# A change to a kernel

A Trainium2 kernel in Tile for eight cores. Each change is traced through the code before it is run; then its result is given, and at the end why.

## The inputs

From the reference program:

~~~python
D_MODEL = 1024
BATCH = 1
SEQ = 1024
DEPTH = 2
D_MIX = D_MODEL
CONV_WIDTH = D_MIX // 4
CONV_GROUPS = 4
CONV_K = 31
MLA_HEADS = 8
MLA_NOPE = 64
MLA_ROPE = 32
MLA_QK = MLA_NOPE + MLA_ROPE
MLA_V = 64
MLA_WIDTH = MLA_HEADS * MLA_V
Q_LORA = 768
KV_LORA = 256
ROPE_THETA = 10000.0
Q_BLOCK = 128
SG_WIDTH = D_MIX - CONV_WIDTH - MLA_WIDTH
SG_HEADS = 4
SG_HEAD_DIM = SG_WIDTH // SG_HEADS
SG_CHUNK = 128
IN_SIZES = (CONV_WIDTH, CONV_WIDTH, CONV_WIDTH,
            Q_LORA, KV_LORA, MLA_ROPE, MLA_WIDTH,
            SG_WIDTH, SG_WIDTH, SG_WIDTH)
IN_COLS = 3 * CONV_WIDTH + Q_LORA + KV_LORA + MLA_ROPE + MLA_WIDTH + 3 * SG_WIDTH
EPS = 1e-6
kernel_name = 'hybrid_conv_mla_sgu_parallel_heads'
_drawn_inputs = setup_float32
def setup_float32(seed: int = 0) -> dict:
    key = jax.random.key(0)
    ks = jax.random.split(key, 24)
    f32 = jnp.float32
    def nrm(k, shape, scale):
        return jax.random.normal(k, shape, f32) * scale
    def gain(k, shape):
        return 1.0 + 0.02 * jax.random.normal(k, shape, f32)
    L = DEPTH
    return {
        'x': jax.random.normal(ks[0], (BATCH, SEQ, D_MODEL), f32),
        'norm_g': gain(ks[1], (L, D_MODEL)),
        'w_in': nrm(ks[2], (L, D_MODEL, IN_COLS), D_MODEL ** -0.5),
        'conv_w': nrm(ks[3], (L, CONV_K, CONV_WIDTH), CONV_K ** -0.5),
        'conv_b': nrm(ks[4], (L, CONV_WIDTH), 0.01),
        'conv_ln_g': gain(ks[5], (L, CONV_WIDTH)),
        'conv_ln_b': nrm(ks[6], (L, CONV_WIDTH), 0.01),
        'conv_pw_w': nrm(ks[7], (L, CONV_WIDTH, CONV_WIDTH), CONV_WIDTH ** -0.5),
        'conv_pw_b': nrm(ks[8], (L, CONV_WIDTH), 0.01),
        'q_norm_g': gain(ks[9], (L, Q_LORA)),
        'w_uq': nrm(ks[10], (L, Q_LORA, MLA_HEADS * MLA_QK), Q_LORA ** -0.5),
        'kv_norm_g': gain(ks[11], (L, KV_LORA)),
        'w_ukv': nrm(ks[12], (L, KV_LORA, MLA_HEADS * (MLA_NOPE + MLA_V)), KV_LORA ** -0.5),
        'qk_q_g': gain(ks[13], (L, MLA_QK)),
        'qk_k_g': gain(ks[14], (L, MLA_QK)),
        'sg_ln_g': gain(ks[15], (L, SG_WIDTH)),
        'sg_ln_b': nrm(ks[16], (L, SG_WIDTH), 0.01),
        'sg_w': nrm(ks[17], (L, SG_HEADS, SG_CHUNK, SG_CHUNK), SG_CHUNK ** -0.5),
        'sg_b': 1.0 + nrm(ks[18], (L, SG_HEADS, SG_CHUNK), 0.1),
        'branch_norm_g': gain(ks[19], (L, D_MIX)),
        'w_out': nrm(ks[20], (L, D_MIX, D_MODEL), D_MIX ** -0.5),
    }
def setup_float32(seed=0):
    import zlib
    import numpy as np
    out = dict(_drawn_inputs(seed))
    spreads = {}
    factors = {'conv_b': 5.094,
     'conv_ln_g': 4.318,
     'conv_ln_b': 8.0,
     'conv_pw_b': 5.572,
     'q_norm_g': 4.163,
     'qk_q_g': 4.172,
     'qk_k_g': 4.588,
     'sg_ln_g': 8.0,
     'sg_ln_b': 27.406,
     'branch_norm_g': 2.699}
    for name, (base, spread) in spreads.items():
        noise = np.random.default_rng([zlib.crc32(name.encode()), seed]).standard_normal(out[name].shape)
        drawn = base * np.exp(spread * noise) if base else spread * noise
        out[name] = __import__('jax').numpy.asarray(drawn.astype(out[name].dtype))
    for name, factor in factors.items():
        out[name] = (out[name] * factor).astype(out[name].dtype)
    return out
def setup_inputs():
    return {k: jnp.asarray(v).astype(jnp.bfloat16) for k, v in setup_float32(0).items()}
~~~

## The kernel

This version passes the check below. Parts that the changes do not touch are left out, as marked.

~~~python
import math
import numpy as np
import ml_dtypes
from concourse import mybir
import concourse.bass as bass
from concourse.replica_groups import get_dma_mask_from_physical, logical_to_physical_core_id
from concourse.libnrt import PhysicalAddress
BF = mybir.dt.bfloat16
HF = mybir.dt.float16
F32 = mybir.dt.float32
AF = mybir.ActivationFunctionType
ALU = mybir.AluOpType
AX = mybir.AxisListType
# ... lines 14 to 16 left out
T = 128
# ... lines 18 to 20 left out
def _tables():
# ... lines 22 to 24 left out
    cs = np.concatenate([np.cos(ang), np.sin(ang)], axis=1).astype(np.float32)
    ident = np.eye(128, dtype=np.float32)
    i = np.arange(128)
    mq = np.where(i[None, :] <= i[:, None], 0.0, NEG)
    mk = np.where(i[:, None] <= i[None, :], 0.0, NEG)
    tri = (i[:, None] <= i[None, :]).astype(np.float32)
    cb = np.concatenate([ident, mq, mk, tri], axis=1).astype(ml_dtypes.bfloat16)
    blk = np.zeros((4, 256), np.float32)
# ... lines 33 to 41 stand in the diff
    blk_d = nc.inline_tensor(blk_np, name="const_blk")
    pid_sp = nc.sync.partition_id()
    pid_v = nc.vector.partition_id()
    import contextlib
    with contextlib.ExitStack() as es:
        cp = es.enter_context(tc.sbuf_pool(name="const", bufs=1))
        wp = es.enter_context(tc.sbuf_pool(name="wts", bufs=1))
        ap = es.enter_context(tc.sbuf_pool(name="act", bufs=1))
        sp = es.enter_context(tc.sbuf_pool(name="small", bufs=2))
        pp = es.enter_context(tc.psum_pool(name="ps", bufs=1))
        _n = [0]
        def ps(tag, shape=(128, 512), dt=F32):
            _n[0] += 1
            return pp.tile(list(shape), dt, tag=tag, bufs=1 if tag == "PV" else 2, name=f"{tag}{_n[0]}")
        def fl(lane, shape=(128, 512), dt=F32):
            _n[0] += 1
            return pp.tile(list(shape), dt, tag=f"fl{lane}" if lane < 2 else "tp", bufs=1, name=f"fl{_n[0]}")
        def tp(shape=(128, 1024), dt=HF):
            _n[0] += 1
            return pp.tile(list(shape), dt, tag="tp", bufs=1, name=f"tp{_n[0]}")
        def sm(n=1, dt=F32):
            _n[0] += 1
            return sp.tile([128, n], dt, bufs=1, name=f"sm{_n[0]}")
        x_sb = ap.tile([128, 1024], BF, tag="xbf", name="x_in")
# ... lines 66 to 71 left out
        last, gate = [], [None]
        DATA = mybir.DependencyInfo(mybir.DependencyClass.Sync, mybir.DependencyReason.DATA)
        def wload(out, in_):
# ... lines 75 to 77 left out
            if gate[0] is not None:
                tc.add_manual_dep(d.ins, gate[0].ins.name, DATA, reason="gate")
# ... lines 80 to 90 left out
        def load(l, *names):
            w = W[l]
            for nm in names:
                if nm == "kv":
                    w["kv"] = win(l, "wkv", 1536, 288)
                elif nm.startswith("cq"):
                    w[nm] = win(l, "w" + nm, 768 + 256 * int(nm[2]), 256)
                elif nm == "ukv":
                    w["ukv"] = wp.tile([128, 2, 1024], BF, tag="wukv", name=f"wukv_{l}")
                    wload(w["ukv"][:], ins["w_ukv"][l].rearrange("(k p) n -> p k n", p=128))
                elif nm == "uq":
                    w["uq"] = wp.tile([128, 6, 768], BF, tag="wuq", name=f"wuq_{l}")
                    for s in range(2):
                        wload(w["uq"][:, :, 384 * s:384 * s + 384],
                              ins["w_uq"][l, :, 384 * s:384 * s + 384].rearrange("(k p) n -> p k n", p=128))
                elif nm == "pw":
                    w["pw"] = wp.tile([128, 2, 256], BF, tag="wpw", name=f"wpw_{l}")
                    wload(w["pw"][:], ins["conv_pw_w"][l].rearrange("(k p) n -> p k n", p=128))
                elif nm == "out":
                    w["out"] = wp.tile([128, 8, 1024], BF, tag="wout", name=f"wout_{l}")
                    for k0, k1 in ((0, 2), (6, 8), (2, 4), (4, 6)):
                        wload(w["out"][:, k0:k1], ins["w_out"][l, k0 * 128:k1 * 128].rearrange("(k p) n -> p k n", p=128))
                else:
                    c0, n, sp_ = {"aag": (0, 512, 2), "uv": (2336, 512, 2), "zc": (512, 256, 1), "zs": (2848, 256, 1),
                                  "zm": (1824, 512, 2)}[nm]
                    w[nm] = win(l, "w" + nm, c0, n, sp_)
# ... lines 117 to 135 left out
        for j, nm in enumerate(("qk_q_g", "qk_k_g")):
# ... lines 137 to 144 left out
        for j, nm in enumerate(("sg_ln_g", "sg_ln_b")):
            nc.sync.dma_start(out=sgl[:, j], in_=ins[nm][:, :].unsqueeze(0).to_broadcast([128, 2, 256]))
        cbias = cp.tile([1, 2, 2, 256], BF, name="cbias")
        for j, nm in enumerate(("conv_b", "conv_pw_b")):
            nc.sync.dma_start(out=cbias[:, j], in_=ins[nm][:, :].unsqueeze(0))
        S.preload_act_table_set("natural_log_exp_and_others")
        idh = cp.tile([128, 128], HF, name="idh")
        V.tensor_copy(idh[:], ident)
        eps = cp.tile([128, 1], F32, name="eps")
# ... lines 154 to 162 left out
        qsc = [cp.tile([128, 1], F32, name=f"qsc{l}") for l in range(2)]
        gbc = [cp.tile([128, 16, 128], HF, name=f"gbc{l}") for l in range(2)]
        wT = cp.tile([128, 8, 128], BF, name="wT")
# ... lines 166 to 198 left out
        def prep_w(lane):
            wt = fl(lane, (128, 8, 128), BF)
            for h in range(8):
                PE.transpose(wt[:, h, :], sgw[:, h, :], ident)
            V.tensor_tensor(out=wT[:], in0=wt[:], in1=tri.unsqueeze(1).to_broadcast([128, 8, 128]), op=ALU.mult)
        def diag_tt(l, c, k0, k1, eng):
            sc = glc[:, 62 * l:62 * l + 62].rearrange("p (k c) -> p c k", c=2)[:, c, k0:k1]
            return eng.tensor_tensor(out=diags[l][:, c, k0:k1, :], in0=ident.unsqueeze(1).to_broadcast([128, k1 - k0, 128]),
                              in1=sc.unsqueeze(2).to_broadcast([128, k1 - k0, 128]), op=ALU.mult)
        def rs(in_, n, scale, outs_):
            L = sm(n)
            S.activation(L[:], in_, AF.Ln, bias=eps[:], scale=scale)
            res = []
            for m, b in outs_:
                o = sm(n)
                if b is None:
                    S.activation(o[:], L[:], AF.Exp, scale=m)
                else:
                    S.activation(o[:], L[:], AF.Exp, scale=m, bias=b)
                res.append(o)
            return L, res
# ... lines 220 to 231 stand in the diff
        V.memset(qsrc[96:128], 0.0)
        V.memset(kvsrc[96:128, :, 0:128], 0.0)
        V.memset(kvsrc[96:97, :, 0:128], 1.0)
        def spin(n):
            d = ps("S", (128, 512))
            for _ in range(n):
                PE.matmul(d[:, 0:128], ones[:], ones[:], start=True, stop=True)
        def a2a(dst, src, stream, pat="R p S f -> S p R f", rep=False):
            with tc.collective(replica_groups=GROUPS, shared_outs=[dst], sems=1, stream=stream) as cc:
                (recv,) = cc.sems
                kw = {"repeat": pat} if rep else {"rearrange": pat}
                inc = cc.remote_dma_broadcast_einops(dst, src, remote_sem=recv, **kw)
                cc.wait_inc(recv, inc, acquire=[dst])
                return cc.last_trigger
        ORD = mybir.DependencyInfo(mybir.DependencyClass.NoSync, mybir.DependencyReason.DATA)
        def pool_after(insts, trig):
            for x in insts:
                tc.add_manual_dep(x.ins, trig.ins.name, ORD, reason="pool order")
        pool_jobs = []
        class St:
# ... lines 252 to 308 stand in the diff
                G.memset(hs[:], 0.0)
                G.tensor_copy(out=hs[:, :, 0:30], in_=z.ub[:, :, 128:158])
# ... lines 311 to 316 stand in the diff
                    for c in range(2):
                        for k in range(0, 31, 4):
                            a.append(diag_tt(1, c, k, min(k + 4, 31), G))
                    pool_after(a, z.htrig)
# ... lines 321 to 465 stand in the diff
            for n in range(2):
                for k in range(4 * n, 4 * n + 4):
                    PE.transpose(xt[:, k, :], x_cur[:, k * 128:(k + 1) * 128], ident if l == 0 else idh)
                V.tensor_tensor(out=hT[:, 4 * n:4 * n + 4], in0=xt[:, 4 * n:4 * n + 4],
                                in1=tok_bc(gla[:, 4 * n:4 * n + 4], 4, 128) if l == 0 else gbc[l][:, 4 * n:4 * n + 4],
                                op=ALU.mult)
            L = sm()
            S.activation(L[:], ssx[:], AF.Ln, bias=eps[:], scale=1.0 / 1024)
            S.activation(rstd[:], L[:], AF.Exp, scale=-0.5)
            S.activation(rstd2[:], L[:], AF.Exp, scale=-1.0)
            V.tensor_scalar(out=nhL[:], in0=L[:], scalar1=-0.5, scalar2=None, op0=ALU.mult)
# ... lines 477 to 483 stand in the diff
                    PE.matmul(pk[:, c * 128:(c + 1) * 128], w["kv"][:, k, c * 128:(c + 1) * 128], hT[:, k, :],
                              start=(k == 0), stop=(k == 7))
            for k in range(8):
                PE.matmul(pk[:, 256:288], hT[:, k, :], w["kv"][:, k, 256:288], start=(k == 0), stop=(k == 7))
            ckg = ap.tile([128, 2, 128], HF, tag="ckg", name=f"ckg{l}")
            cks = ap.tile([128, 2, 128], HF, tag="cks", name=f"cks{l}")
            krss, krj = sm(), sm(32)
            kr, krt, krr = sm(32), sm(32), sm(32)
            V.tensor_tensor(out=ckg[:], in0=pk[:, 0:256].rearrange("p (a b)->p a b", a=2),
                            in1=tok_bc(gla[:, 28 + 2 * l:30 + 2 * l], 2, 128), op=ALU.mult)
            S.activation(cks[:].rearrange("p a b -> p (a b)"), pk[:, 0:256], AF.Square, scale=1.0 / 16)
            S.activation(krr[:], pk[:, 256:288], AF.Copy)
            S.activation(krj[:], krr[:], AF.Square, accum_out=krss[:])
            def kr_ev(E):
                V.tensor_tensor(out=krb[:], in0=krss[:], in1=rstd2[:], op=ALU.mult)
                E.tensor_tensor(out=krt[:, 0:16], in0=krr[:, 16:32], in1=rt[l][:, 3, 0:16], op=ALU.mult)
                E.tensor_tensor(out=krt[:, 16:32], in0=krr[:, 0:16], in1=rt[l][:, 3, 16:32], op=ALU.mult)
# ... lines 501 to 504 left out
                pq = ps("T", (128, 3, 128))
# ... lines 506 to 523 left out
            pkn = ps("S", (128, 8, 64))
            pv = ps("S", (128, 8, 64))
            uk = w["ukv"][:].rearrange("p k (h d) -> p k h d", h=8)
            Lkv, lnskv, skv, skv2 = sm(), sm(), sm(), sm()
# ... lines 528 to 540 left out
            def k_b():
                V.tensor_scalar(out=ssk[:], in0=kss[:], scalar1=skv2[:], scalar2=krb[:], op0=ALU.mult, op1=ALU.add)
                _, f_ = rs(ssk[:], 8, 1.0 / 96, [(-0.5, lnskv[:]), (-0.5, nhL[:])])
# ... lines 544 to 549 left out
            def k_t():
                ptk = tp((128, 8, 128))
                for h in range(8):
                    PE.transpose(ptk[0:96, h, :], kf[:, h, :], idh)
                return ptk
            kvd = ap.tile([128, 8, 256], HF, tag="kvd", name=f"kvd{l}")
            G.memset(kvd[:, :, 192:193], 1.0)
            lnsq, Lq, sq2 = sm(), sm(), sm()
            def q_s():
                for k in range(6):
                    PE.matmul(pk[:, 401:402], cqs[:, k, :], ones[:, 0:1], start=(k == 0), stop=(k == 5))
                S.activation(Lq[:], pk[:, 401:402], AF.Ln, bias=eps[:], scale=rstd2[:])
                V.tensor_scalar(out=lnsq[:], in0=Lq[:], scalar1=-0.5, scalar2=nhL[:], op0=ALU.mult, op1=ALU.add)
                S.activation(sq2[:], lnsq[:], AF.Exp, scale=2.0)
# ... lines 564 to 568 left out
            k_s()
            kr_ev(V if l == 0 else G)
            cq_mm(1)
            k_b()
            sq1 = cq_ev(1)
# ... lines 574 to 580 stand in the diff
            qss = sm(8)
            pqs = []
            def hb(t, a, b):
                return t[:, a:b].unsqueeze(1).to_broadcast([128, 4, b - a])
            def q_mm(i):
                pq = ps("T", (128, 4, 96))
                for k in range(6):
                    PE.matmul(pq[:], cqg[:, k, :], w["uq"][:, k, 384 * i:384 * i + 384], start=(k == 0), stop=(k == 5))
                pqs.append(pq)
            def q_sq(i):
                qsq = ap.tile([128, 4, 96], F32, tag="qsq", bufs=2, name=f"qsq{l}{i}")
                S.activation(qsq[:], pqs[i][:], AF.Square, scale=96.0 ** -0.5)
                V.tensor_reduce(out=qss[:, 4 * i:4 * i + 4], in_=qsq[:], axis=AX.X, op=ALU.add)
            def q_n():
                _, (fq,) = rs(qss[:], 8, sq2[:], [(-0.5, lnsq[:])])
                for i in range(2):
                    sl = slice(4 * i, 4 * i + 4)
                    V.tensor_tensor(out=qf[:, sl], in0=pqs[i][:], in1=tok_bc(fq[:, sl], 4, 96), op=ALU.mult)
            def q_r(i, E):
                sl = slice(4 * i, 4 * i + 4)
                E.tensor_tensor(out=t2[:, sl, 0:16], in0=qf[:, sl, 80:96], in1=hb(rtb[l][:, 1, :], 0, 16), op=ALU.mult)
                E.tensor_tensor(out=t2[:, sl, 16:32], in0=qf[:, sl, 64:80], in1=hb(rtb[l][:, 1, :], 16, 32), op=ALU.mult)
                E.tensor_tensor(out=qf[:, sl, 64:96], in0=qf[:, sl, 64:96], in1=hb(rtb[l][:, 0, :], 0, 32), op=ALU.mult)
# ... lines 604 to 677 stand in the diff
                        o = st[:, (j - 4 * t) * 128:(j - 4 * t + 1) * 128]
# ... lines 679 to 716 stand in the diff
            ssm = sm()
            S.activation(junk[:, 512:1024], ym[:], AF.Square, accum_out=ssm[:])
            _, (r_m,) = rs(ssm[:], 1, 1.0 / 512, [(-0.5, None)])
            pym = tp((128, 8, 128))
            for c in range(4):
                PE.transpose(pym[:, c, :], ym[:, c * 128:(c + 1) * 128], idh)
            V.tensor_tensor(out=z.yT[:, 2:6], in0=pym[:, 0:4], in1=gbc[l][:, 10:14], op=ALU.mult)
            xn = ap.tile([128, 1024], HF if l == 0 else BF, tag="xf" if l == 0 else "xbf", name=f"xn{l}")
            for n in range(2):
                po = ps("S")
                for j, k in enumerate(range(2, 6)):
                    PE.matmul(po[:], z.yT[:, k, :], w["out"][:, k, n * 512:(n + 1) * 512], start=(j == 0), stop=(j == 3))
# ... lines 729 to 738 stand in the diff
            prep_a()
            prep_c()
            prep_r(0)
# ... lines 742 to 749 stand in the diff
            for arm in tc.SwitchCoreId([ET.Pool], n=256):
                r = arm.logical % 8
                base = arm.logical - r
                phys = [logical_to_physical_core_id(base + i, arm.node_id_4) for i in range(8)]
                masks = [get_dma_mask_from_physical(p, phys[0]) for p in phys]
                pa = PhysicalAddress.from_phys(phys[0], node_id=arm.node_id_4)
                for n in range(2):
                    cc.remote_dma(xg[n][:, r, :], xo[:, n * 512:(n + 1) * 512], remote_sem=cc.sems[n], pid=pa.pnc,
# ... lines 758 to 762 left out
~~~

## The check

Each version is built for the chip and then run in the instruction-level simulator with its race detector on. The run must end, and the outputs must be finite and agree with the reference within bounds. A version can fail by a data race, a semaphore race, a deadlock, NaN or inf, wrong values, a read of memory that it has not written, or a refusal by the build. The simulator fills memory that was never written with NaN and refuses most reads of bytes that still belong to an earlier tile. Tile gives a tile its slot at its first write; tiles of one tag take their slots in the order in which the code first writes them, while other ready work may be reordered; a deadlock over slots is found when the kernel is built.

## Change 1, to the kernel above

~~~diff
--- before.py
+++ after.py
@@ -33,9 +33,76 @@
     for g in range(4):
         blk[g, g * 64:(g + 1) * 64] = 1.0
     return cs, cb, blk.astype(ml_dtypes.bfloat16)
+class Clock:
+    def __init__(self):
+        self.reset()
+    def reset(self):
+        self.free, self.cur, self.eng = {"P": 0.0, "V": 0.0, "A": 0.0}, 0.0, None
+    def use(self, eng, cost):
+        hop = 0.0 if self.eng in (None, "P") and eng == "P" else (0.1 if eng == self.eng else 0.2)
+        self.cur = max(self.free[eng], self.cur + hop) + cost
+        self.free[eng], self.eng = self.cur, eng
+class Timed:
+    def __init__(self, eng, key, clock):
+        self._e, self._k, self._c = eng, key, clock
+    def __getattr__(self, name):
+        f = getattr(self._e, name)
+        if name in ("dma_start", "preload_act_table_set", "partition_id"):
+            return f
+        def call(*a, **k):
+            r = f(*a, **k)
+            o = k.get("out", a[0] if a else None)
+            if name in ("tensor_reduce", "bn_stats"):
+                o = k.get("in_", a[1] if len(a) > 1 else o)
+            n = 1
+            for d in o.shape[1:]:
+                n *= d
+            self._c.use(self._k, {"P": 0.02 + 0.00045 * n, "V": 0.08 + 0.00104 * n, "A": 0.09 + 0.00083 * n}[self._k])
+            return r
+        return call
+class Plan:
+    def __init__(self, clock):
+        self.c, self.ev, self.jobs = clock, {}, []
+    def start(self, lane, bonus=0.0, first=0.0):
+        j = [list(lane), None, None, None, first, bonus]
+        self.jobs.append(j)
+        self._next(j)
+    def mark(self, name, delay=0.0):
+        self.ev[name] = self.c.cur + delay
+    def _next(self, j):
+        while True:
+            if j[1] is None:
+                if not j[0]:
+                    self.jobs.remove(j)
+                    return
+                j[3], j[1] = j[0].pop(0)
+            try:
+                d = next(j[1])
+                j[2] = (d,) if isinstance(d, str) else d
+                return
+            except StopIteration:
+                self.ev[j[3]] = self.c.cur
+                j[1] = None
+    def run(self, until=None):
+        while self.jobs and (until is None or until not in self.ev):
+            best = None
+            for j in self.jobs:
+                eng, deps = j[2][0], j[2][1:]
+                if any(d not in self.ev for d in deps):
+                    continue
+                rdy = max([j[4]] + [self.ev[d] for d in deps]) + 0.2
+                t = max(self.c.free[eng], rdy)
+                key = t - j[5]
+                if best is None or key < best[0]:
+                    best = (key, j, rdy)
+            _, j, rdy = best
+            self.c.cur, self.c.eng = rdy, None
+            self._next(j)
+            j[4] = self.c.cur
 def kernel(tc, ins, outs):
     nc = tc.nc
-    V, S, G, PE = nc.vector, nc.scalar, nc.gpsimd, nc.tensor
+    plan_clock = Clock()
+    V, S, G, PE = Timed(nc.vector, "V", plan_clock), Timed(nc.scalar, "A", plan_clock), nc.gpsimd, Timed(nc.tensor, "P", plan_clock)
     cs_np, cb_np, blk_np = _tables()
     cs_d = nc.inline_tensor(cs_np, name="rope_cs")
     cb_d = nc.inline_tensor(cb_np, name="const_bf")
@@ -220,12 +287,12 @@
         def sigm(in_, n, scale, lane):
             _n[0] += 1
             e = ap.tile([128, n], F32, tag=f"sg{n}_{lane}", name=f"sg{_n[0]}")
+            yield "A"
             S.activation(e[:], in_, AF.Exp, scale=scale)
-            yield
+            yield "A"
             S.activation(e[:], e[:], AF.Ln, bias=1.0)
-            yield
+            yield "A"
             S.activation(e[:], e[:], AF.Exp, scale=-1.0)
-            yield
             return e
         kvsrc = ap.tile([128, 8, 192], HF, name="kvsrc")
         qsrc = ap.tile([128, 8, 128], HF, name="qsrc")
@@ -252,57 +319,33 @@
             pass
         def tok_bc(ap_, n, m):
             return ap_.unsqueeze(2).to_broadcast([128, n, m])
-        class Lanes:
-            def __init__(self, n=3):
-                self.pending, self.active, self.done, self.pos = [[] for _ in range(n)], [None] * n, set(), 0
-            def add(self, lane, name, gen, start=0):
-                self.pending[lane].append((name, gen, start))
-            def tick(self, n=1, lanes=(0, 1, 2)):
-                for _ in range(n):
-                    for i in lanes:
-                        if self.active[i] is None and self.pending[i] and self.pending[i][0][2] <= self.pos:
-                            name, gen, _s = self.pending[i].pop(0)
-                            self.active[i] = (name, gen(i))
-                        if self.active[i] is not None:
-                            try:
-                                next(self.active[i][1])
-                            except StopIteration:
-                                self.done.add(self.active[i][0])
-                                self.active[i] = None
-            def until(self, *names):
-                while not all(n in self.done for n in names):
-                    yield
-            def finish(self):
-                self.pos = 1000
-                while any(self.pending) or any(a is not None for a in self.active):
-                    self.tick()
-        def layer(l, x_cur, plan):
+        def layer(l, x_cur, lanes):
             w = W[l]
             z = St()
-            bg = Lanes()
-            tick = bg.tick
+            plan = Plan(plan_clock)
             hT = ap.tile([128, 8, 128], HF, tag="hT", name=f"hT{l}")
             junk = ap.tile([128, 1024], BF, tag="junk", name=f"junk{l}")
             z.yT = ap.tile([128, 8, 128], HF, tag="yT", name=f"yT{l}")
             z.xp = ap.tile([128, 1024], F32, tag="xp", name=f"xp{l}")
             rstd, rstd2, nhL, nrstd = sm(), sm(), sm(), sm()
             def proj(p, nm, c0=0, step=2):
-                n = w[nm].shape[2]
                 for k in range(8):
+                    if k % step == 0:
+                        yield ("P", "w:" + nm)
+                    n = w[nm].shape[2]
                     PE.matmul(p[:, c0:c0 + n], hT[:, k, :], w[nm][:, k, :], start=(k == 0), stop=(k == 7))
-                    if k % step == step - 1:
-                        yield
             def f_aag(i):
                 pa = fl(i)
                 yield from proj(pa, "aag")
                 sa = yield from sigm(pa[:, 256:512], 256, nrstd[:], i)
+                yield "V"
                 u = ap.tile([128, 256], HF, tag="u", name=f"u{l}")
                 V.scalar_tensor_tensor(out=u[:], in0=pa[:, 0:256], scalar=rstd[:], in1=sa[:], op0=ALU.mult, op1=ALU.mult)
-                yield
+                yield "P"
                 put = fl(i, (128, 8, 128), HF)
                 for c in range(2):
                     PE.transpose(put[:, c, :], u[:, c * 128:(c + 1) * 128], idh)
-                yield
+                yield "V"
                 z.ub = ap.tile([128, 2, 160], HF, tag="ub", name=f"ub{l}")
                 V.tensor_copy(z.ub[:, :, 30:158], put[:, 0:2, :])
                 hs = ap.tile([128, 2, 32], HF, tag="hs", name=f"hs{l}")
@@ -311,6 +354,7 @@
                 z.hd = ap.tile([128, 9, 64], HF, tag="hd", name=f"hd{l}")
                 G.memset(z.hd[:, 0, :], 0.0)
                 z.htrig = a2a(z.hd[:, 1:9, :], hs[:].rearrange("p a b -> p (a b)"), f"h{l}", pat="R p f -> S p R f", rep=True)
+                plan.mark("halo", 2.8)
                 if l == 0:
                     a = [bc_in(0, 1)]
                     a += [bc_in(1, 1), bc_in(1, 0)] + prep_r(1)
@@ -321,145 +365,157 @@
             def f_uv(i):
                 puv = fl(i)
                 yield from proj(puv, "uv")
+                yield "A"
                 gsq = ap.tile([128, 512], F32, tag="gsq", name=f"gsq{l}")
                 S.activation(gsq[:], puv[:], AF.Square, scale=rstd[:])
-                yield
+                yield "V"
                 V.tensor_scalar(out=gsq[:], in0=gsq[:], scalar1=2 * 0.7978845608 * 0.044715, scalar2=2 * 0.7978845608,
                                 op0=ALU.mult, op1=ALU.add)
+                yield "V"
                 V.scalar_tensor_tensor(out=gsq[:], in0=puv[:], scalar=rstd[:], in1=gsq[:], op0=ALU.mult, op1=ALU.mult)
-                yield
                 sg = yield from sigm(gsq[:], 512, -1.0, i)
+                yield "V"
                 z.gu = ap.tile([128, 512], F32, tag="gu", name=f"gu{l}")
                 V.scalar_tensor_tensor(out=z.gu[:, 256:512], in0=puv[:, 256:512], scalar=rstd[:], in1=sg[:, 256:512],
                                        op0=ALU.mult, op1=ALU.mult)
+                yield "V"
                 bn, mv = sm(6), sm(2)
                 V.bn_stats(bn[:], z.gu[:, 256:512])
+                yield "V"
                 V.bn_aggr(mv[:], bn[:])
-                yield
-                _, (rsg,) = rs(mv[:, 1:2], 1, 1.0, [(-0.5, None)])
+                yield "A"
+                L_ = sm()
+                S.activation(L_[:], mv[:, 1:2], AF.Ln, bias=eps[:])
+                yield "A"
+                rsg = sm()
+                S.activation(rsg[:], L_[:], AF.Exp, scale=-0.5)
+                yield "V"
                 V.scalar_tensor_tensor(out=z.gu[:, 0:256], in0=puv[:, 0:256], scalar=rstd[:], in1=sg[:, 0:256],
                                        op0=ALU.mult, op1=ALU.mult)
-                yield
+                yield "V"
                 z.vn = ap.tile([128, 256], HF, tag="vn", name=f"vn{l}")
                 V.tensor_scalar(out=z.vn[:], in0=z.gu[:, 256:512], scalar1=mv[:, 0:1], scalar2=rsg[:],
                                 op0=ALU.subtract, op1=ALU.mult)
-                yield
+                yield "V"
                 V.tensor_tensor(out=z.vn[:], in0=z.vn[:], in1=sgl[:, 0, l], op=ALU.mult)
+                yield "V"
                 V.tensor_tensor(out=z.vn[:], in0=z.vn[:], in1=sgl[:, 1, l], op=ALU.add)
             def f_zz(i):
                 pz = fl(i)
                 yield from proj(pz, "zc", 0, 4)
                 yield from proj(pz, "zs", 256, 4)
                 sz = yield from sigm(pz[:], 512, nrstd[:], i)
+                yield "V"
                 z.gz = ap.tile([128, 512], HF, tag="gz", name=f"gz{l}")
                 V.scalar_tensor_tensor(out=z.gz[:], in0=pz[:], scalar=rstd[:], in1=sz[:], op0=ALU.mult, op1=ALU.mult)
             def f_zm(i):
                 pzm = fl(i)
                 yield from proj(pzm, "zm")
                 szm = yield from sigm(pzm[:], 512, nrstd[:], i)
+                yield "V"
                 z.gm = ap.tile([128, 512], HF, tag="gm", name=f"gm{l}")
                 V.scalar_tensor_tensor(out=z.gm[:], in0=pzm[:], scalar=rstd[:], in1=szm[:], op0=ALU.mult, op1=ALU.mult)
+            def norm_rows(y, n, j0, tag):
+                yield "A"
+                ss, L_, r_ = sm(), sm(), sm()
+                S.activation(junk[:, j0:j0 + n], y[:], AF.Square, accum_out=ss[:])
+                yield "A"
+                S.activation(L_[:], ss[:], AF.Ln, bias=eps[:], scale=1.0 / n)
+                yield "A"
+                S.activation(r_[:], L_[:], AF.Exp, scale=-0.5)
+                yield "V"
+                yn = ap.tile([128, n], HF, tag=tag, name=f"{tag}{l}")
+                V.tensor_scalar(out=yn[:], in0=y[:], scalar1=r_[:], scalar2=None, op0=ALU.mult)
+                return yn
             def f_mix(i):
-                yield from bg.until("uv", "zz")
+                yield ("V", "uv", "zz")
                 V.tensor_tensor(out=z.gu[:, 0:256], in0=z.gu[:, 0:256], in1=z.gz[:, 256:512], op=ALU.mult)
+                yield ("P", "wT")
                 pmx = fl(i)
                 PE.matmul(pmx[:, 0:256], sgb[:, l, :], blk[:, :], start=True, stop=False)
                 for h in range(4):
                     PE.matmul(pmx[:, h * 64:(h + 1) * 64], wT[:, 4 * l + h, :], z.vn[:, h * 64:(h + 1) * 64], start=False, stop=(h == 3))
-                yield
-                yield
+                yield "V"
                 ys = ap.tile([128, 256], F32, tag="ys", name=f"ys{l}")
                 V.tensor_tensor(out=ys[:], in0=z.gu[:, 0:256], in1=pmx[:, 0:256], op=ALU.mult)
-                yield
-                sss = sm()
-                S.activation(junk[:, 0:256], ys[:], AF.Square, accum_out=sss[:])
-                yield
-                _, (r_s,) = rs(sss[:], 1, 1.0 / 256, [(-0.5, None)])
-                yield
-                ysn = ap.tile([128, 256], HF, tag="ysn", name=f"ysn{l}")
-                V.tensor_scalar(out=ysn[:], in0=ys[:], scalar1=r_s[:], scalar2=None, op0=ALU.mult)
-                yield
+                ysn = yield from norm_rows(ys, 256, 0, "ysn")
+                yield "P"
                 pys = fl(i, (128, 8, 128), HF)
                 for c in range(2):
                     PE.transpose(pys[:, c, :], ysn[:, c * 128:(c + 1) * 128], idh)
-                yield
+                yield "V"
                 V.tensor_tensor(out=z.yT[:, 6:8], in0=pys[:, 0:2], in1=gbc[l][:, 14:16], op=ALU.mult)
             def f_conv(i):
+                yield ("V", "halo")
                 V.tensor_copy(z.ub[:, :, 0:30],
                               z.hd[:, bass.ds(pid_v, 1), :].rearrange("p o (a b) -> p (o a) b", a=2)[:, :, 0:30])
-                yield
                 dg = diags[l]
                 pcv = fl(i)
                 for c in range(2):
                     o = pcv[:, c * 128:(c + 1) * 128]
                     for k in range(31):
+                        if k % 8 == 0:
+                            yield "P"
                         PE.matmul(o, z.ub[:, c, k:k + 128], dg[:, c, k, :], start=(k == 0), stop=False)
-                        if k % 16 == 15:
-                            yield
                     PE.matmul(o, ones[0:1, :], cbias[:, 0, l, c * 128:(c + 1) * 128], start=False, stop=True)
-                    yield
                 bn2, mv2 = sm(6), sm(2)
+                yield "V"
                 V.bn_stats(bn2[:], pcv[:, 0:256])
+                yield "V"
                 V.bn_aggr(mv2[:], bn2[:])
-                yield
-                _, (rcl,) = rs(mv2[:, 1:2], 1, 1.0, [(-0.5, None)])
-                yield
+                yield "A"
+                L_, rcl = sm(), sm()
+                S.activation(L_[:], mv2[:, 1:2], AF.Ln, bias=eps[:])
+                yield "A"
+                S.activation(rcl[:], L_[:], AF.Exp, scale=-0.5)
+                yield "V"
                 cn = ap.tile([128, 256], HF, tag="cn", name=f"cn{l}")
                 V.tensor_scalar(out=cn[:], in0=pcv[:, 0:256], scalar1=mv2[:, 0:1], scalar2=rcl[:],
                                 op0=ALU.subtract, op1=ALU.mult)
-                yield
+                yield "P"
                 pct = fl(i, (128, 8, 128), HF)
                 for c in range(2):
                     PE.transpose(pct[:, c, :], cn[:, c * 128:(c + 1) * 128], idh)
-                yield
+                yield "V"
                 cl = ap.tile([128, 2, 128], F32, tag="cl", name=f"cl{l}")
                 for c in range(2):
                     V.tensor_scalar(out=cl[:, c, :], in0=pct[:, c, :], scalar1=glb[:, 16 + 2 * l + c:17 + 2 * l + c],
                                     scalar2=glb[:, 20 + 2 * l + c:21 + 2 * l + c], op0=ALU.mult, op1=ALU.add)
-                yield
                 clf = cl[:].rearrange("p a b -> p (a b)")
                 scl = yield from sigm(clf, 256, -1.0, i)
+                yield "V"
                 csl = ap.tile([128, 2, 128], HF, tag="csl", name=f"csl{l}")
                 V.tensor_tensor(out=csl[:].rearrange("p a b -> p (a b)"), in0=clf, in1=scl[:], op=ALU.mult)
-                yield
+                yield ("P", "w:pw")
                 ppw = fl(i)
                 for c in range(2):
                     PE.matmul(ppw[:, 0:256], csl[:, c, :], w["pw"][:, c, :], start=(c == 0), stop=False)
                 PE.matmul(ppw[:, 0:256], ones[0:1, :], cbias[:, 1, l, :], start=False, stop=True)
-                yield
-                yield from bg.until("zz")
+                yield ("V", "zz")
                 yc = ap.tile([128, 256], F32, tag="yc", name=f"yc{l}")
                 V.tensor_tensor(out=yc[:], in0=ppw[:, 0:256], in1=z.gz[:, 0:256], op=ALU.mult)
-                yield
-                ssc = sm()
-                S.activation(junk[:, 256:512], yc[:], AF.Square, accum_out=ssc[:])
-                yield
-                _, (r_c,) = rs(ssc[:], 1, 1.0 / 256, [(-0.5, None)])
-                yield
-                ycn = ap.tile([128, 256], HF, tag="ycn", name=f"ycn{l}")
-                V.tensor_scalar(out=ycn[:], in0=yc[:], scalar1=r_c[:], scalar2=None, op0=ALU.mult)
-                yield
+                ycn = yield from norm_rows(yc, 256, 256, "ycn")
+                yield "P"
                 pyc = fl(i, (128, 8, 128), HF)
                 for c in range(2):
                     PE.transpose(pyc[:, c, :], ycn[:, c * 128:(c + 1) * 128], idh)
-                yield
+                yield "V"
                 V.tensor_tensor(out=z.yT[:, 0:2], in0=pyc[:, 0:2], in1=gbc[l][:, 8:10], op=ALU.mult)
             def f_po(i):
-                yield from bg.until("mix", "conv")
                 for n in range(2):
+                    yield ("P", "mix", "conv", "w:out")
                     po = fl(i)
                     for j, k in enumerate((6, 7, 0, 1)):
+                        if j == 2:
+                            yield "P"
                         PE.matmul(po[:], z.yT[:, k, :], w["out"][:, k, n * 512:(n + 1) * 512], start=(j == 0), stop=(j == 3))
-                        if j % 2:
-                            yield
+                    yield "V"
                     V.tensor_tensor(out=z.xp[:, n * 512:(n + 1) * 512], in0=po[:], in1=x_cur[:, n * 512:(n + 1) * 512], op=ALU.add)
-                    yield
             def f_late(i):
+                yield "P"
                 prep_w(i)
-                yield
+                plan.mark("wT")
             gens = dict(aag=f_aag, uv=f_uv, zz=f_zz, zm=f_zm, mix=f_mix, conv=f_conv, po=f_po, late=f_late)
-            for lane, nm, start in plan:
-                bg.add(lane, nm, gens[nm], start)
             xt = tp((128, 8, 128), BF if l == 0 else HF)
             ssx = sm()
             S.activation(junk[:], x_cur[:], AF.Square, accum_out=ssx[:])
@@ -477,7 +533,6 @@
             V.tensor_scalar(out=nrstd[:], in0=rstd[:], scalar1=-1.0, scalar2=None, op0=ALU.mult)
             if l == 0:
                 prep_b()
-            bg.pos = 1
             pk = ps("PV")
             for c in range(2):
                 for k in range(8):
@@ -574,7 +629,6 @@
             sq1()
             k_c()
             S.activation(skv[:], lnskv[:], AF.Exp)
-            bg.pos = 2
             qf = ap.tile([128, 8, 96], HF, tag="qf", name=f"qf{l}")
             t2 = ap.tile([128, 8, 32], HF, tag="t2", name=f"t2{l}")
             qd = ap.tile([128, 8, 128], HF, tag="qd", name=f"qd{l}")
@@ -604,74 +658,94 @@
                 E.tensor_tensor(out=qf[:, sl, 64:96], in0=qf[:, sl, 64:96], in1=t2[:, sl], op=ALU.add)
             def q_t(i):
                 for h in range(4 * i, 4 * i + 4):
-                    PE.transpose(ptq[0:96, h, :], qf[:, h, :], idh)
-            def q_e(i):
-                return V.tensor_scalar(out=qsrc[0:96, 4 * i:4 * i + 4], in0=ptq[0:96, 4 * i:4 * i + 4], scalar1=qsc[l][0:96],
-                                       scalar2=None, op0=ALU.mult)
+                    PE.transpose(z.ptq[0:96, h, :], qf[:, h, :], idh)
             q_mm(0)
             q_sq(0)
             q_mm(1)
             q_s()
             q_sq(1)
             q_n()
-            ptk = k_t()
-            bg.pos = 3
-            S.activation(kvsrc[:, :, 128:192], pv[:], AF.Copy, scale=skv[:])
-            S.activation(kvsrc[0:96, :, 0:128], ptk[0:96], AF.Copy)
-            a2a(kvd[:, :, 0:192], kvsrc[:], f"kv{l}")
-            if l == 0:
-                load(0, "uv")
-            q_r(0, V)
-            q_r(1, V)
-            tick(QT[l][0])
-            ptq = tp((128, 8, 128))
-            q_t(0)
-            q_t(1)
-            gate[0] = V.tensor_scalar(out=qsrc[0:96], in0=ptq[0:96], scalar1=qsc[l][0:96], scalar2=None, op0=ALU.mult)
-            qtrig = a2a(qd[:], qsrc[:], f"q{l}")
-            if l == 0:
-                pool_after([diag_tt(0, 1, k, min(k + 4, 31), G) for k in range(16, 31, 4)], qtrig)
-            if l == 0:
-                load(0, "zc", "zs", "zm", "pw", "out")
-                load(1, "kv", "cq0", "cq1", "cq2")
-            else:
-                load(1, "pw", "out")
-            bg.pos = 4
-            tick(QT[l][2])
+            def arrive(*names):
+                for nm in names:
+                    plan.ev["w:" + nm] = ARR[l][nm]
+            def m_qk():
+                yield "P"
+                ptk = k_t()
+                yield "A"
+                S.activation(kvsrc[:, :, 128:192], pv[:], AF.Copy, scale=skv[:])
+                S.activation(kvsrc[0:96, :, 0:128], ptk[0:96], AF.Copy)
+                a2a(kvd[:, :, 0:192], kvsrc[:], f"kv{l}")
+                plan.mark("kvd", 2.7)
+                if l == 0:
+                    load(0, "uv")
+                    arrive("uv")
+                yield "V"
+                q_r(0, V)
+                q_r(1, V)
+                yield "P"
+                z.ptq = tp((128, 8, 128))
+                q_t(0)
+                q_t(1)
+                yield "V"
+                gate[0] = V.tensor_scalar(out=qsrc[0:96], in0=z.ptq[0:96], scalar1=qsc[l][0:96], scalar2=None, op0=ALU.mult)
+                qtrig = a2a(qd[:], qsrc[:], f"q{l}")
+                plan.mark("qd", 2.3)
+                if l == 0:
+                    pool_after([diag_tt(0, 1, k, min(k + 4, 31), G) for k in range(16, 31, 4)], qtrig)
+                    load(0, "zc", "zs", "zm", "pw", "out")
+                    arrive("zc", "zs", "zm", "pw", "out")
+                    load(1, "kv", "cq0", "cq1", "cq2")
+                else:
+                    load(1, "out")
+                    arrive("out")
             osrc = ap.tile([128, 8, 64], HF, tag="osrc", name=f"osrc{l}")
             order = list(range(7, -1, -1))
-            mbs, pts, po_t = {}, {}, {}
-            def a_S(i):
-                nk = (i + 1) * 128
-                nt = (nk + 511) // 512
-                mb = sm(1, HF)
-                mx = sm(2)
-                for t in range(nt):
+            mbs, pts, po_t, stl = {}, {}, {}, {}
+            tiles = [(i, t) for i in order for t in range((i + 4) // 4)]
+            def m_S():
+                for n, (i, t) in enumerate(tiles):
+                    yield ("P", "kvd", "qd") + ((f"x{n - 2}",) if n >= 2 else ())
+                    nk = (i + 1) * 128
                     wd = min(512, nk - 512 * t)
                     st = ps("S")
-                    dg = (t == nt - 1)
+                    dg = (t == i // 4)
                     PE.matmul(st[:, 0:wd].rearrange("p (a b) -> p a b", b=128), qd[0:96, i, :],
                               kvd[0:96, 4 * t:4 * t + wd // 128, 0:128], start=True, stop=not dg)
                     if dg:
                         PE.matmul(st[:, wd - 128:wd], ident, mq, start=False, stop=True)
-                    if nt == 1:
-                        V.tensor_reduce(out=mb[:], in_=st[:, 0:wd], axis=AX.X, op=ALU.max, negate=True)
+                    stl[n] = st[:, 0:wd]
+                    plan.mark(f"s{n}")
+            def m_X():
+                mx = None
+                for n, (i, t) in enumerate(tiles):
+                    yield ("V", f"s{n}")
+                    if t == 0:
+                        mb, mx = sm(1, HF), sm(2)
+                        mbs[i] = mb
+                    if i < 4:
+                        V.tensor_reduce(out=mb[:], in_=stl[n], axis=AX.X, op=ALU.max, negate=True)
+                        plan.mark(f"x{n}")
                     else:
-                        V.tensor_reduce(out=mx[:, t:t + 1], in_=st[:, 0:wd], axis=AX.X, op=ALU.max)
-                if nt == 2:
-                    V.tensor_scalar(out=mb[:], in0=mx[:, 0:1], scalar1=mx[:, 1:2], scalar2=-1.0, op0=ALU.max, op1=ALU.mult)
-                mbs[i] = mb
-            def a_M(g):
-                ii = [i for i in order if i // 4 == g]
+                        V.tensor_reduce(out=mx[:, t:t + 1], in_=stl[n], axis=AX.X, op=ALU.max)
+                        plan.mark(f"x{n}")
+                        if t == 1:
+                            V.tensor_scalar(out=mb[:], in0=mx[:, 0:1], scalar1=mx[:, 1:2], scalar2=-1.0, op0=ALU.max, op1=ALU.mult)
+                    plan.mark(f"b{i}")
+            def m_M(g):
+                yield ("P",) + tuple(f"b{i}" for i in range(4 * g, 4 * g + 4))
                 pm = ps("T" if g else "S")
-                for i in ii:
+                for i in range(4 * g, 4 * g + 4):
                     o = (i % 4) * 128
                     PE.matmul(pm[96:97, o:o + 128], mbs[i][:], idh[:], start=True, stop=True)
+                yield "A"
                 S.activation(qd[96:97, 4 * g:4 * g + 4, :], pm[96:97, :].rearrange("p (a b) -> p a b", b=128), AF.Copy)
-            def a_T(i):
-                pT = ap.tile([128, 8, 128], HF, tag="pT", bufs=3, name=f"pT{l}{i}")
-                pts[i] = pT
-                for t in range((i + 4) // 4):
+                plan.mark(f"M{g}")
+            ptl = {}
+            def m_T():
+                for n, (i, t) in enumerate(tiles):
+                    yield ("P", f"M{i // 4}") + ((f"e{n - 2}",) if n >= 2 else ()) + ((f"V{i + 3}",) if i + 3 < 8 else ())
+                    if t == 0:
+                        pts[i] = ap.tile([128, 8, 128], HF, tag="pT", bufs=3, name=f"pT{l}{i}")
                     nb = min(4, i + 1 - 4 * t)
                     st = ps("T")
                     for j in range(4 * t, 4 * t + nb):
@@ -679,38 +753,47 @@
                         PE.matmul(o, kvd[0:97, j, 0:128], qd[0:97, i, :], start=True, stop=(j != i))
                         if j == i:
                             PE.matmul(o, ident, mk, start=False, stop=True)
-                    S.activation(pT[:, 4 * t:4 * t + nb, :], st[:, 0:nb * 128].rearrange("p (a b) -> p a b", b=128), AF.Exp)
-            def a_V(i):
-                g = i // 4
-                if g not in po_t:
-                    po_t[g] = ps("PV" if g else "S")
-                po = po_t[g][:, 0:260].rearrange("p (a b) -> p a b", a=4)
-                for j in range(i + 1):
-                    PE.matmul(po[:, i % 4, :], pts[i][:, j, :], kvd[:, j, 128:193], start=(j == 0), stop=(j == i))
-                if i % 4 == 0:
-                    ri = sm(4)
-                    V.reciprocal(ri[:], po[:, :, 64])
-                    gate[0] = V.tensor_tensor(out=osrc[:, 4 * g:4 * g + 4, :], in0=po[:, :, 0:64], in1=tok_bc(ri[:], 4, 64),
-                                              op=ALU.mult)
-            steps = []
-            for i in order:
-                steps.append((a_S, i))
-                if i == 3:
-                    steps.append((a_M, 1))
-            steps += [(a_T, 7), (a_M, 0), (a_T, 6)]
-            for i in range(7, -1, -1):
-                steps.append((a_V, i))
-                if i >= 2:
-                    steps.append((a_T, i - 2))
-            for s, (f, i) in enumerate(steps):
-                bg.pos = 5 + s
-                f(i)
-                tick(NT[l][0] if f is a_S else NT[l][1])
+                    ptl[n] = (st, nb)
+                    plan.mark(f"t{n}")
+            def m_E():
+                for n, (i, t) in enumerate(tiles):
+                    yield ("A", f"t{n}")
+                    st, nb = ptl[n]
+                    S.activation(pts[i][:, 4 * t:4 * t + nb, :], st[:, 0:nb * 128].rearrange("p (a b) -> p a b", b=128), AF.Exp)
+                    plan.mark(f"e{n}")
+            def m_V():
+                for i in order:
+                    g = i // 4
+                    yield ("P", f"e{max(n for n, (a, _) in enumerate(tiles) if a == i)}")
+                    if g not in po_t:
+                        po_t[g] = ps("PV" if g else "S")
+                    po = po_t[g][:, 0:260].rearrange("p (a b) -> p a b", a=4)
+                    for j in range(i + 1):
+                        PE.matmul(po[:, i % 4, :], pts[i][:, j, :], kvd[:, j, 128:193], start=(j == 0), stop=(j == i))
+                    plan.mark(f"V{i}")
+                    if i % 4 == 0:
+                        yield "V"
+                        ri = sm(4)
+                        V.reciprocal(ri[:], po[:, :, 64])
+                        gate[0] = V.tensor_tensor(out=osrc[:, 4 * g:4 * g + 4, :], in0=po[:, :, 0:64],
+                                                  in1=tok_bc(ri[:], 4, 64), op=ALU.mult)
             od = ap.tile([128, 8, 64], HF, tag="od", name=f"od{l}")
+            plan_clock.reset()
+            plan_clock.free["V"] = 1.5
+            arrive(*(("aag",) if l == 0 else ("aag", "pw", "uv", "zc", "zs", "zm")))
+            if l == 1:
+                plan.ev["wT"] = 0.0
+            gens = dict(aag=f_aag, uv=f_uv, zz=f_zz, zm=f_zm, mix=f_mix, conv=f_conv, po=f_po, late=f_late)
+            for nm, g_ in (("qk", m_qk()), ("V", m_V()), ("T", m_T()), ("E", m_E()), ("M1", m_M(1)), ("M0", m_M(0)),
+                           ("S", m_S()), ("X", m_X())):
+                plan.start([("j" + nm, g_)], bonus=0.4)
+            for i, names in enumerate(lanes):
+                plan.start([(nm, gens[nm](i)) for nm in names], bonus=0.2 if i == 0 else 0.0, first=5.0 if i == 2 else 0.0)
+            plan.run(until="jV")
             a2a(od[:], osrc[:], f"o{l}")
             if l == 0:
-                load(1, "ukv", "uq", "aag", "uv", "zc", "zs", "zm")
-            bg.finish()
+                load(1, "ukv", "uq", "aag", "pw", "uv", "zc", "zs", "zm")
+            plan.run()
             spin(20)
             ym = ap.tile([128, 512], HF, tag="ym", name=f"ym{l}")
             V.tensor_tensor(out=ym[:], in0=od[:].rearrange("p a b -> p (a b)"), in1=z.gm[:], op=ALU.mult)
@@ -729,10 +812,9 @@
                 V.scalar_tensor_tensor(out=xn[:, n * 512:(n + 1) * 512], in0=po[:], scalar=r_m[:],
                                        in1=z.xp[:, n * 512:(n + 1) * 512], op0=ALU.mult, op1=ALU.add)
             return xn
-        PL0 = [(0, "aag", 3), (0, "conv", 11), (0, "po", 40), (1, "uv", 5), (1, "late", 5), (1, "mix", 5), (2, "zz", 6), (2, "zm", 6)]
-        PL1 = [(0, "aag", 3), (0, "conv", 8), (0, "po", 40), (1, "uv", 4), (1, "mix", 4), (2, "zz", 5), (2, "zm", 5)]
-        NT = [(2, 2), (2, 2)]
-        QT = [(4, 1, 4), (5, 1, 4)]
+        LANES = [[["aag", "conv", "po"], ["late", "uv", "mix"], ["zz", "zm"]], [["aag", "conv", "po"], ["uv", "mix"], ["zz", "zm"]]]
+        ARR = [dict(aag=0.0, uv=3.0, zc=6.5, zs=8.0, zm=11.0, pw=12.0, out=18.0),
+               dict(aag=0.0, uv=0.0, zc=0.0, zs=0.0, zm=0.0, pw=0.0, out=12.0)]
         ET = mybir.EngineType
         with tc.manual_schedule(engines={ET.PE, ET.DVE, ET.Activation, ET.SP}):
             spin(60)
@@ -742,8 +824,8 @@
             for c in range(2):
                 for k in range(0, 16 if c else 31, 4):
                     diag_tt(0, c, k, min(k + 4, 31), G)
-            x1 = layer(0, x_sb, PL0)
-            xo = layer(1, x1, PL1)
+            x1 = layer(0, x_sb, LANES[0])
+            xo = layer(1, x1, LANES[1])
         xg = [wp.tile([128, 8, 512], BF, tag=f"diag{n}", name=f"xg{n}") for n in range(2)]
         out_v = outs[0][0].rearrange("(r p) f -> p r f", p=128)
         with tc.collective(replica_groups=GROUPS, shared_outs=[g[:] for g in xg], sems=2, stream="fin") as cc:
~~~

### Trace

1. The diff, in order:
- Adds `Clock`, `Timed`, `Plan`: Python cost bookkeeping that decides emission order. `V`, `S`, `PE` become proxies.
- `sigm`, `f_aag`, `f_uv`, `f_zz`, `f_zm`, `f_mix`, `f_conv`, `f_po`, `f_late`: each yield now names an engine, and some also events. Tags fl0, fl1, tp.
- `norm_rows` replaces three inline row norms (`junk`, `ysn`, `ycn`).
- `m_qk`: ptk, `z.ptq` (tag tp), both a2a calls, loads and `arrive`.
- `a_S` splits into `m_S` (PE, tag S) and `m_X` (DVE maxima, `mbs`); `a_M`, `a_T`, `a_V` become `m_M`, `m_T`/`m_E`, `m_V`.
- Load of layer 1's "pw" moves to the end of layer 0; `LANES`, `ARR` replace `PL0`, `PL1`, `NT`, `QT`.

2. Do the proxies keep operands intact? `call` runs `r = f(*a, **k)` first and only then measures `o.shape`. Arguments and return values pass through, so only the order of emission can change. Inside `manual_schedule` that order is each listed engine's queue order, and Tile derives dependencies from it: a read emitted before its producer gets no edge to that producer.

3. Weights named before they exist? `n = w[nm].shape[2]` now stands after `yield ("P", "w:" + nm)`, and `arrive` follows `load`. `w["pw"]` and `w["out"]` are read after their `w:` events. Closed by those yields.

4. Slot tag S, two buffers. `m_S` yields `(f"x{n - 2}",)` for n >= 2, so tile n is written after the reduce of tile n-2 is emitted; tiles 0 and 1 replace pkn and pv, and "kvd" is marked after pv's Copy. M0's pm needs b0, which comes after x11. No PE instruction blocks on an access emitted later on PE there.

5. Slot tag T: `m_T` waits for `e{n-2}`, and M1's pm follows pqs, read in `q_n`. The pT ring has three buffers and the wait `V{i + 3}`. These hold.

6. Tag tp is shared by ptk, ptq and lane 2. In layer 0, "w:zc" exists only after the `gate[0]` read of ptq. In layer 1 it exists at 0.0 and only `first=5.0` holds lane 2 back, giving ready 5.2. ptq's transposes become ready near 5.5 with bonus 0.4, so key about 5.1 against 5.2. The margin is thin and depends on DVE contention; an interleaving with pz's four projection segments would put a PE cycle on one slot. Left open as a possible second fault.

7. Events for the maxima. `tiles` is (7,0),(7,1),(6,0),(6,1),(5,0),(5,1),(4,0),(4,1),(3,0),(2,0),(1,0),(0,0), n = 0..11. In `m_X`, for i >= 4:
- t = 0: `mb, mx = sm(1, HF), sm(2)`, then only `V.tensor_reduce(out=mx[:, t:t + 1], ...)`.
- t = 1: the second maximum, then `V.tensor_scalar(out=mb[:], ...)`, the only write of mb.

`plan.mark(f"b{i}")` stands at the loop's level, outside `if t == 1`. So b4 enters `plan.ev` after n = 6, when `mbs[4]` is registered but has no write. For i = 7, 6, 5 the second tile precedes n = 6, so those are written. For i < 4 mb is written before the mark.

8. Who uses b4? `m_M(1)` yields `("P", "b4", "b5", "b6", "b7")` and then runs `PE.matmul(pm[96:97, o:o + 128], mbs[i][:], ...)` for i = 4..7. Right after X6 its dependencies are all in `ev`. Does the plan still pick X7 first?

Let x6 be the clock after X6. M1's ready time is x6 + 0.2 from b4. X7's is x6 + 0.2 from its own j[4], with s7 earlier because S7 needed only x5. Both carry bonus 0.4. If PE is free by x6 + 0.2 the keys are equal floats, and `key < best[0]` keeps the earlier job. Start order is qk, V, T, E, M1, M0, S, X: M1 wins. Only a PE busy beyond x6 + 0.2 would let X7 go first.

9. PE load in layer 0, by the plan's own costs.
- ptk ends 0.82; the Copies end 2.78; q_r ends 5.31; prep_w's DVE multiply ends about 6.46; ptq's copy ends about 7.68. Hence qd about 9.98.
- Take S0 at 10.35, a little late. X ends: x0 11.6, x1 12.6 (mb 12.8), x2 13.8, x3 14.7 (14.9), x4 15.9, x5 16.6 (16.8), x6 17.8.
- Lane 1 and lane 2 DVE steps (bonus 0) lose to X, whose next key is x - 0.2, so uv and zz stall on DVE from about 13 and zm has no PE work yet.
- Lane 0: halo at about 11.9; the conv copy then ties with X for DVE and loses, since X was started before lane 0, so no conv segment is on PE before M1.

10. After X6, M1 has t = 18.02, key 17.62; X7 has key 17.62. M1 is picked, and PE emits the matmul on `mbs[4]` before X7 emits its `tensor_scalar`. Since the conv copy loses its tie with X, PE is less busy, and the tie of M1 and X7 stands.

11. Could something order the read anyway? `mbs[4]` comes from `sm`, uniquely named with bufs=1, so no earlier tile supplies bytes. Tile gives the slot at the first write, which is X7's. The matmul sees a tile with no write before it: the value is unwritten memory, or an access to a tile without a slot. X7's later write would only be ordered after the read.

12. Layer 1 takes the same `m_X` and `m_M` and gives a second chance for the same order.

13. Moved "pw" load: `wpw` has one buffer, and layer 1's DMA is emitted before `plan.run()` finishes layer 0. The release of the old tile waits for conv's `ppw` matmuls on PE, and nothing printed makes those wait on that SP entry. No cycle is seen; wload's inner lines are left out.

14. Weighing: the early b4 mark is a definite wrong event, and by the plan's arithmetic it bites in layer 0. The tp interleave of step 6 is only possible. The forecast is a read of `mbs[4]` before anything has written it; the remaining doubt is the hand-run clock and how the tool names the refusal.

Verdict before the run: it reads memory that it has not written, or goes out of bounds (chance of passing: 10 in 100).

### Result

The version read memory that it had not written, or went out of bounds.

~~~text
concourse.bass_interp.WorkerFailure: Worker process crashed during simulation: 1 (exit code 1), 2 (exit code 1), 3 (exit code 1), 4 (exit code 1), 5 (exit code 1), 6 (exit code 1), 7 (exit code 1), 8 (exit code 1)
Worker 1 raised RuntimeError: Attempt to read data for sbuf tensor sm63_695 (id: 112) accessed memory that's uninitialized
(The other workers' errors are in this exception's `raised`, and on stderr.)
~~~

## Trying a fix

Steps 7, 8, 10 and 11 found this fault. The uninitialized "sbuf tensor sm63_695" on worker 1 is very likely `mbs[4]`, a tile from `sm`: `b4` is marked after tile n = 6, before its `tensor_scalar`. The number 63 counts names through left-out lines, and 695 and id 112 cannot be recounted.

~~~diff
--- before.py
+++ after.py
@@ -731,5 +731,6 @@
                         if t == 1:
                             V.tensor_scalar(out=mb[:], in0=mx[:, 0:1], scalar1=mx[:, 1:2], scalar2=-1.0, op0=ALU.max, op1=ALU.mult)
-                    plan.mark(f"b{i}")
+                    if t == i // 4:
+                        plan.mark(f"b{i}")
             def m_M(g):
                 yield ("P",) + tuple(f"b{i}" for i in range(4 * g, 4 * g + 4))
~~~

For i of 4 and more the mark now follows the tile with t = 1, hence the write of `mb`; for i < 4 nothing changes. M1 cannot be emitted before X7. No tile or byte is added. The failed version was built and reached simulation, and both plans keep their order up to M1, so the tp interleave of step 6 is unlikely. A later order that shifts, or a fault hidden behind this stop, remains the risk. Chance of passing: 80 in 100.

The patched version passed the check.

The run confirms that marking `b{i}` after the last tile of a block is enough in the simulator; the patched version was not run on a chip. It does not identify `sm63_695` by itself. The patch cures the fault, since M1 now follows the write of every maximum it reads. It gives up only M1's early place before X7; the split into jobs stays. The other printed marks in the attention jobs show no such slip.

## Why change 1 failed

The deciding rule is that Tile takes dependencies from the order in which the code emits its instructions, so a read traced before its producer has no write to depend on. Before the change, `a_S(i)` handled both tiles of a block in one call, and `(a_M, 1)` came only after `a_S` for i = 3.

A chip could be harmed too (not run): nothing makes the matmul wait for the write, so the row-96 bias takes leftover bytes. A value close to the right one would cancel against the softmax sum, but one far from it or a NaN pattern would not.

The trace in hindsight. The forecast was right. Steps 7, 8 and 10 hold; a recount from step 9's S0 at 10.35 gives x6 = 17.83, so M1 and X7 are both ready at about 18.03 with key 17.63. S8 ties too but was started after M1. One detail of step 1 is false, without effect on the forecast: `norm_rows` replaces two inline row norms (`ysn` in `f_mix` and `ycn` in `f_conv`), not three; the norm of `ym` stays inline. The projections of step 6 and the "pw" load of step 13 stand in the patched version as well, and its pass shows that neither fails in the simulator. Step 13 rested on left-out lines of `wload`. The result settles step 11's doubt: the read was refused as uninitialized memory.

To carry over. When straight-line code is split into generators ordered by named events, check that each event is marked only after the write its consumer reads, on every trip of a loop whose result is finished only on the last one.
